# Tidying of semaphore declarations, a schedule list and the PE row-turning branch in the fused conv and attention kernel

A Trainium2 kernel in raw Bass, reviewed for correctness before it was run.

## The reference

~~~python
import math
import jax, jax.numpy as jnp
from jax import lax
import numpy as np
D_MODEL = 1024
BATCH = 1
SEQ = 1024
DEPTH = 2
DEC_BATCH = 8
DEC_SEQ = 4
PAST_LEN = 1024
PAGE_SIZE = 128
N_MIXERS = 2
EXPAND = 2
BRANCH_W = EXPAND * D_MODEL
CONV_WIDTH = 31
HEAD_DIM = 64
VAL_DIM = 2 * HEAD_DIM
N_HEADS = BRANCH_W // VAL_DIM
N_KV_HEADS = N_HEADS // 4
GROUP = N_HEADS // N_KV_HEADS
Q_W = N_HEADS * 2 * HEAD_DIM
KV_W = N_KV_HEADS * 2 * HEAD_DIM
ROT_DIM = HEAD_DIM // 4
ROPE_THETA = 500000.0
BLOCK_Q = 128
RMS_EPS = 1e-6
LN_EPS = 1e-5
SCALE = HEAD_DIM ** -0.5
N_CONV_LAYERS = (DEPTH + N_MIXERS - 1) // N_MIXERS
N_ATTN_LAYERS = DEPTH // N_MIXERS
kernel_name = 'hybrid_conformer_conv_diff_attn_step'
def rmsnorm(x, g, eps=RMS_EPS):
    xf = x.astype(jnp.float32)
    y = xf * lax.rsqrt(jnp.mean(xf * xf, axis=-1, keepdims=True) + eps)
    return (y * g.astype(jnp.float32)).astype(x.dtype)
def layernorm(x, g, b, eps=LN_EPS):
    xf = x.astype(jnp.float32)
    mu = jnp.mean(xf, axis=-1, keepdims=True)
    xc = xf - mu
    y = xc * lax.rsqrt(jnp.mean(xc * xc, axis=-1, keepdims=True) + eps)
    return (y * g.astype(jnp.float32) + b.astype(jnp.float32)).astype(x.dtype)
def conv_mixer(h, prev, w_in, dw_w, dw_b, ln_g, ln_b, w_out):
    z = jnp.einsum('ntd,de->nte', h, w_in)
    a, b, gate = jnp.split(z, 3, axis=-1)
    u = a * jax.nn.sigmoid(b)
    u_pad = jnp.concatenate([prev.astype(u.dtype), u], axis=1)
    c = lax.conv_general_dilated(u_pad, dw_w[:, None, :].astype(u.dtype), (1,), 'VALID',
                                 dimension_numbers=('NWC', 'WIO', 'NWC'),
                                 feature_group_count=BRANCH_W) + dw_b
    c = jax.nn.silu(layernorm(c, ln_g, ln_b))
    y = jnp.einsum('nte,ed->ntd', c * jax.nn.silu(gate), w_out)
    return y, u_pad[:, -(CONV_WIDTH - 1):]
def rope(x, pos):
    half = ROT_DIM // 2
    inv_freq = ROPE_THETA ** (-jnp.arange(half, dtype=jnp.float32) / half)
    ang = pos.astype(jnp.float32)[:, None] * inv_freq[None, :]
    cos = jnp.cos(ang)[:, None, None, :]
    sin = jnp.sin(ang)[:, None, None, :]
    xr = x[..., :ROT_DIM].astype(jnp.float32)
    x1, x2 = xr[..., :half], xr[..., half:]
    rot = jnp.concatenate([x1 * cos - x2 * sin, x2 * cos + x1 * sin], axis=-1).astype(x.dtype)
    return jnp.concatenate([rot, x[..., ROT_DIM:]], axis=-1)
def diff_lambda(lq1, lk1, lq2, lk2, lam_init):
    f = lambda a, b: jnp.exp(jnp.sum(a.astype(jnp.float32) * b.astype(jnp.float32)))
    return f(lq1, lk1) - f(lq2, lk2) + lam_init
def attn_project(h, pos, w_in):
    n, t = h.shape[:2]
    z = jnp.einsum('ntd,de->nte', h, w_in)
    q, k, v, gate = jnp.split(z, [Q_W, Q_W + KV_W, Q_W + 2 * KV_W], axis=-1)
    q = rope(q.reshape(n, t, N_HEADS, 2, HEAD_DIM), pos).reshape(n, t, N_KV_HEADS, GROUP, 2, HEAD_DIM)
    k = rope(k.reshape(n, t, N_KV_HEADS, 2, HEAD_DIM), pos)
    v = v.reshape(n, t, N_KV_HEADS, VAL_DIM)
    return q, k, v, gate
def diff_attend(q, k, v, q_pos, k_pos, lam):
    s = jnp.einsum('ntkgch,nskch->nkgcts', q, k, preferred_element_type=jnp.float32) * SCALE
    mask = k_pos[None, :] <= q_pos[:, None]
    s = jnp.where(mask, s, -jnp.inf)
    p = jax.nn.softmax(s, axis=-1)
    a = p[:, :, :, 0] - lam * p[:, :, :, 1]
    return jnp.einsum('nkgts,nskv->ntkgv', a, v.astype(jnp.float32))
def attn_output(o, gate, subln_g, lam_init, w_out):
    n, t = gate.shape[:2]
    o = rmsnorm(o, subln_g) * (1.0 - lam_init)
    o = o.reshape(n, t, BRANCH_W).astype(gate.dtype)
    return jnp.einsum('nte,ed->ntd', o * jax.nn.silu(gate), w_out)
def attn_prompt(h, w_in, lam, subln_g, lam_init, w_out):
    n, t = h.shape[:2]
    pos = jnp.arange(t, dtype=jnp.int32)
    q, k, v, gate = attn_project(h, pos, w_in)
    nb = t // BLOCK_Q
    qb = jnp.moveaxis(q.reshape((n, nb, BLOCK_Q) + q.shape[2:]), 1, 0)
    pb = pos.reshape(nb, BLOCK_Q)
    o = lax.map(lambda qp: diff_attend(qp[0], k, v, qp[1], pos, lam), (qb, pb))
    o = jnp.moveaxis(o, 0, 1).reshape((n, t) + o.shape[3:])
    y = attn_output(o, gate, subln_g, lam_init, w_out)
    return y, k.reshape(n, t, N_KV_HEADS, 2 * HEAD_DIM), v
def attn_sample(h, k_pages, v_pages, page_table, w_in, lam, subln_g, lam_init, w_out):
    n, t = h.shape[:2]
    past = page_table.shape[1] * PAGE_SIZE
    pos = past + jnp.arange(t, dtype=jnp.int32)
    q, k, v, gate = attn_project(h, pos, w_in)
    k_past = k_pages[page_table].reshape(n, past, N_KV_HEADS, 2, HEAD_DIM).astype(k.dtype)
    v_past = v_pages[page_table].reshape(n, past, N_KV_HEADS, VAL_DIM).astype(v.dtype)
    k_all = jnp.concatenate([k_past, k], axis=1)
    v_all = jnp.concatenate([v_past, v], axis=1)
    k_pos = jnp.arange(past + t, dtype=jnp.int32)
    o = diff_attend(q, k_all, v_all, pos, k_pos, lam)
    y = attn_output(o, gate, subln_g, lam_init, w_out)
    return y, k.reshape(n, t, N_KV_HEADS, 2 * HEAD_DIM), v
def setup_inputs(seed: int = 0) -> dict:
    key = jax.random.key(seed)
    ks = jax.random.split(key, 24)
    f32 = jnp.float32
    nrm = lambda k, shape, s: s * jax.random.normal(k, shape, f32)
    n_pages = PAST_LEN // PAGE_SIZE
    n_phys = (DEC_BATCH * n_pages * 5) // 4
    page_table = jax.random.permutation(ks[5], n_phys)[:DEC_BATCH * n_pages]
    page_table = page_table.reshape(DEC_BATCH, n_pages).astype(jnp.int32)
    return {
        'x_prompt': nrm(ks[0], (BATCH, SEQ, D_MODEL), 1.0),
        'x_sample': nrm(ks[1], (DEC_BATCH, DEC_SEQ, D_MODEL), 1.0),
        'state_conv': nrm(ks[2], (N_CONV_LAYERS, DEC_BATCH, CONV_WIDTH - 1, BRANCH_W), 0.5),
        'cache_k': nrm(ks[3], (N_ATTN_LAYERS, n_phys, PAGE_SIZE, N_KV_HEADS, 2 * HEAD_DIM), 1.0),
        'cache_v': nrm(ks[4], (N_ATTN_LAYERS, n_phys, PAGE_SIZE, N_KV_HEADS, VAL_DIM), 1.0),
        'page_table': page_table,
        'norm_g': 1.0 + nrm(ks[6], (DEPTH, D_MODEL), 0.02),
        'final_norm_g': 1.0 + nrm(ks[7], (D_MODEL,), 0.02),
        'conv_w_in': nrm(ks[8], (N_CONV_LAYERS, D_MODEL, 3 * BRANCH_W), D_MODEL ** -0.5),
        'conv_dw_w': nrm(ks[9], (N_CONV_LAYERS, CONV_WIDTH, BRANCH_W), CONV_WIDTH ** -0.5),
        'conv_dw_b': nrm(ks[10], (N_CONV_LAYERS, BRANCH_W), 0.01),
        'conv_ln_g': 1.0 + nrm(ks[11], (N_CONV_LAYERS, BRANCH_W), 0.02),
        'conv_ln_b': nrm(ks[12], (N_CONV_LAYERS, BRANCH_W), 0.01),
        'conv_w_out': nrm(ks[13], (N_CONV_LAYERS, BRANCH_W, D_MODEL), BRANCH_W ** -0.5),
        'attn_w_in': nrm(ks[14], (N_ATTN_LAYERS, D_MODEL, Q_W + 2 * KV_W + BRANCH_W), D_MODEL ** -0.5),
        'attn_lambda_q1': nrm(ks[15], (N_ATTN_LAYERS, HEAD_DIM), 0.1),
        'attn_lambda_k1': nrm(ks[16], (N_ATTN_LAYERS, HEAD_DIM), 0.1),
        'attn_lambda_q2': nrm(ks[17], (N_ATTN_LAYERS, HEAD_DIM), 0.1),
        'attn_lambda_k2': nrm(ks[18], (N_ATTN_LAYERS, HEAD_DIM), 0.1),
        'attn_subln_g': 1.0 + nrm(ks[19], (N_ATTN_LAYERS, VAL_DIM), 0.02),
        'attn_w_out': nrm(ks[20], (N_ATTN_LAYERS, BRANCH_W, D_MODEL), BRANCH_W ** -0.5),
    }
def reference(x_prompt, x_sample, state_conv, cache_k, cache_v, page_table, norm_g, final_norm_g,
              conv_w_in, conv_dw_w, conv_dw_b, conv_ln_g, conv_ln_b, conv_w_out,
              attn_w_in, attn_lambda_q1, attn_lambda_k1, attn_lambda_q2, attn_lambda_k2,
              attn_subln_g, attn_w_out):
    yp, ys = x_prompt, x_sample
    conv_p, conv_s, k_p, v_p, k_s, v_s = [], [], [], [], [], []
    for i in range(DEPTH):
        j = i // N_MIXERS
        hp = rmsnorm(yp, norm_g[i])
        hs = rmsnorm(ys, norm_g[i])
        if i % N_MIXERS == 0:
            cw = (conv_w_in[j], conv_dw_w[j], conv_dw_b[j], conv_ln_g[j], conv_ln_b[j], conv_w_out[j])
            zeros = jnp.zeros((hp.shape[0], CONV_WIDTH - 1, BRANCH_W), hp.dtype)
            op, sp = conv_mixer(hp, zeros, *cw)
            os_, ss = conv_mixer(hs, state_conv[j], *cw)
            conv_p.append(sp)
            conv_s.append(ss)
        else:
            lam_init = 0.8 - 0.6 * math.exp(-0.3 * i)
            lam = diff_lambda(attn_lambda_q1[j], attn_lambda_k1[j], attn_lambda_q2[j], attn_lambda_k2[j], lam_init)
            op, kp, vp = attn_prompt(hp, attn_w_in[j], lam, attn_subln_g[j], lam_init, attn_w_out[j])
            os_, kq, vq = attn_sample(hs, cache_k[j], cache_v[j], page_table, attn_w_in[j], lam,
                                      attn_subln_g[j], lam_init, attn_w_out[j])
            k_p.append(kp)
            v_p.append(vp)
            k_s.append(kq)
            v_s.append(vq)
        yp = yp + op
        ys = ys + os_
    y_prompt = rmsnorm(yp, final_norm_g)
    y_sample = rmsnorm(ys, final_norm_g)
    return (y_prompt, y_sample, jnp.stack(conv_p), jnp.stack(conv_s),
            jnp.stack(k_p), jnp.stack(v_p), jnp.stack(k_s), jnp.stack(v_s))
_drawn_inputs = setup_inputs
def setup_inputs(seed=0):
    import zlib
    import numpy as np
    out = dict(_drawn_inputs(seed))
    spreads = {}
    factors = {'final_norm_g': 2.861,
     'conv_dw_b': 6.337,
     'conv_ln_g': 5.872,
     'conv_ln_b': 8.0,
     'attn_lambda_q1': 2.691,
     'attn_lambda_k1': 3.695,
     'attn_lambda_q2': 2.873,
     'attn_lambda_k2': 5.814,
     'attn_subln_g': 8.0}
    for name, (base, spread) in spreads.items():
        noise = np.random.default_rng([zlib.crc32(name.encode()), seed]).standard_normal(out[name].shape)
        drawn = base * np.exp(spread * noise) if base else spread * noise
        out[name] = __import__('jax').numpy.asarray(drawn.astype(out[name].dtype))
    for name, factor in factors.items():
        out[name] = (out[name] * factor).astype(out[name].dtype)
    return out
~~~

## The kernel before

This version passed the check below.

Parts that the change does not touch are left out, as marked.

~~~python
from contextlib import ExitStack
import math
import numpy as np
import concourse.bass as bass
from concourse import mybir
F32 = mybir.dt.float32
F32R = mybir.dt.float32r
I32 = mybir.dt.int32
ALU = mybir.AluOpType
ACT = mybir.ActivationFunctionType
AX = mybir.AxisListType
P = 128
D = 1024
KD = D // P
NP_TOK, NB, NT = 1024, 8, 4
NS_TOK = NB * NT
T = NP_TOK + NS_TOK
CH = T // 3
E = 2048
JT = E // P
TAPS = 31
PAD = TAPS - 1
WIN = PAD + NT
NG, GH = 4, 4
HD, VD = 64, 128
ROT = HD // 4
THETA = 500000.0
PAST, PAGE = 1024, 128
PAGES = PAST // PAGE
QT = NP_TOK // P
SCALE = HD ** -0.5
RMS_EPS, LN_EPS = 1e-6, 1e-5
LAM_INIT = 0.8 - 0.6 * math.exp(-0.3)
MASKED = -float(2 ** 100)
C_NG1, C_NG2, C_FNG, C_DWB, C_LNG, C_LNB, C_SUB, N_COLS = 0, 8, 16, 24, 40, 56, 72, 73
U_CONV, U_COUT, U_ATT, U_AOUT, N_UNITS = 0, 48, 64, 104, 120
POOL_TAPS = 10
POOL_FIRST = 4
# ... lines 39 to 51 left out
def host_constants():
    pos = np.concatenate([np.arange(NP_TOK), np.tile(PAST + np.arange(NT), NB)]).astype(np.float32)
    half = ROT // 2
    inv = np.float32(THETA) ** (-np.arange(half, dtype=np.float32) / np.float32(half))
    ang = pos[None, :] * inv[:, None].astype(np.float32)
    cos, sin = np.ones((P, T), np.float32), np.zeros((P, T), np.float32)
    swap = np.zeros((P, P), np.float32)
# ... lines 59 to 64 left out
    t = np.arange(P)
    causal = np.where(t[None, :] <= t[:, None], 0.0, MASKED).astype(np.float32)
    g, c, h, s = np.meshgrid(np.arange(NG), np.arange(2), np.arange(GH), np.arange(NT), indexing="ij")
    g, c, h, s = (v.reshape(-1) for v in (g, c, h, s))
    newmask = np.where(np.arange(NT)[None, :] <= s[:, None], 0.0, MASKED).astype(np.float32)
    rows = np.zeros((P, NG * GH * NT), np.float32)
    rows[np.arange(P), (g * GH + h) * NT + s] = 1.0
# ... lines 72 to 74 left out
N_SMALL = 3 * P + NG * GH * NT + NT + 2
def build(nc, a, o):
    ctx = ExitStack()
    with ctx:
        def sem(name):
            return ctx.enter_context(nc.semaphore(name))
        base = (nc.sbuf_base + 31) // 32 * 32
        cursor = [base]
        def place(name, shape, dt=F32, at=None):
            size = (int(np.prod(shape[1:])) * 4 + 31) // 32 * 32
            if at is None:
                at = cursor
            t = nc.alloc_sbuf_tensor_at(name, list(shape), dt, offset=at[0])
            at[0] += size
            return t
# ... lines 90 to 105 left out
        wlo = [place(f"w_lo{s}", [P, KD, P], F32R) for s in range(2)]
        SLOT = 4 * T
        slots0 = cursor[0]
        assert slots0 + 46 * SLOT <= 229344, slots0
        def slot(n):
            return [slots0 + n * SLOT]
        ps = nc.alloc_psum_tensor("ps", [P, 8, 512], F32)
        def pset(s):
            return ps[:, 3 * s:3 * s + 3, 0:CH]
        def chunks(ap):
            return ap.rearrange("p (c n) -> p c n", c=3)
        Hhi = place("Hhi", [P, KD, T], F32R, slot(0))
        Hlo = place("Hlo", [P, KD, T], F32R, slot(8))
        Ghi = place("Ghi", [P, JT, T], F32R, slot(0))
        C = place("C", [P, JT, T], F32, slot(16))
        Glo = place("Glo", [P, JT, T], F32R, slot(16))
        Y = place("Y", [P, KD, T], F32, slot(32))
        xres = [place(f"xres{s}", [P, T], F32, slot(40 + s)) for s in range(2)]
        ssum = place("ssum", [P, T], F32, slot(42))
        sq = place("sq", [P, T], F32, slot(43))
        csum = place("csum", [P, T], F32, slot(45))
        def scratch(name, shape):
            return nc.dram_tensor(name, shape, F32, kind="Internal").ap()
        res_d = [scratch("res0", [P, KD, T]), scratch("res1", [P, KD, T])]
        gate_d = [scratch("gate0", [JT, P, T]), scratch("gate1", [JT, P, T])]
        rstd_d = scratch("rstd_heads", [JT, NP_TOK])
        q_d = scratch("q_rot", [JT, P, T])
        k_d = scratch("k_rot", [NG, P, T])
        raw_in = [sem("raw_in0"), sem("raw_in1")]
        w_hi, w_lo, w_used = sem("w_hi"), sem("w_lo"), sem("w_used")
        act_step, dve_step, pool_step = Count(sem("act_step")), Count(sem("dve_step")), Count(sem("pool_step"))
        w_cin = a["conv_w_in"][0].rearrange("(k p) e -> p k e", p=P)
        w_cout = a["conv_w_out"][0].rearrange("(f k p) e -> f p k e", p=P, f=2)
        w_ain = a["attn_w_in"][0].rearrange("(k p) e -> p k e", p=P)
        w_aout = a["attn_w_out"][0].rearrange("(f k p) e -> f p k e", p=P, f=2)
        def conv_src(col, kind):
            return w_cin[:, :, bass.ds(col + (E, 0, 2 * E)[kind], P)]
        def out_src(w, pair, q):
            return w[q // 2][:, :, bass.ds((pair * 2 + q % 2) * P, P)]
        ATT_ORDER = list(range(16)) + list(range(16, 24)) + list(range(24, 40))
        def att_src(u):
            return w_ain[:, :, bass.ds(u * P, P)]
        def load_unit(sp, n, s, src):
            sp.wait_ge(w_lo, n - 1)
            sp.dma_start(raw[s][:, :, :], src).then_inc(raw_in[s], 16)
        def make_hi(act, n, s, turn, reused=True):
            act.wait_ge(raw_in[s], turn * 16)
            if reused:
                act.wait_ge(w_used, n - 1)
            act.activation(whi[s][:, :, :], raw[s][:, :, :], ACT.Copy).then_inc(w_hi, 1)
        def make_lo(pool, n, s):
            pool.wait_ge(w_hi, n + 1)
            pool.tensor_tensor(wlo[s][:, :, :], raw[s][:, :, :], whi[s][:, :, :].bitcast(F32),
                               ALU.subtract).then_inc(w_lo, 1)
        def unit(pe, n, s, dst, rhs_hi, rhs_lo, start=True, stop=True, before_chunk=None):
            pe.wait_ge(w_lo, n + 1)
            for c in range(3):
                if before_chunk:
                    before_chunk(c)
                for k in range(KD):
                    for w, r in ((whi[s], rhs_hi), (whi[s], rhs_lo), (wlo[s], rhs_hi)):
                        mm = pe.matmul(ps[:, 3 * dst + c, 0:CH], w[:, k, :], r(k)[:, c * CH:(c + 1) * CH],
                                       start=start and k == 0 and w is whi[s] and r is rhs_hi,
                                       stop=stop and k == KD - 1 and w is wlo[s])
            mm.then_inc(w_used, 1)
        def h_hi(k):
            return Hhi[:, k, :]
        def h_lo(k):
            return Hlo[:, k, :]
        NXT = QT + 1
# ... lines 176 to 182 left out
        def spread(pe, cols9, bank, p0=P - NS_TOK):
            for t in range(NXT):
                n = tok_rows(t)
                a0 = p0 if n < P else 0
                k = P if a0 == P - n else n
                mm = pe.matmul(ps[:, bank + t // 4, (t % 4) * P:(t % 4) * P + n],
                               cols9[0:k, t:t + 1].to_broadcast([k, P]), ident[0:k, a0:a0 + n],
# ... lines 190 to 195 left out
        class Norm:
# ... lines 197 to 199 left out
            BY_DVE = (0, 3, 6)
            GATED_BY_DVE = (11, 13, 15)
# ... lines 202 to 215 left out
        def norm_add(pool, nm, k, first):
            pool.wait_ge(nm.sq_ready, nm.t - KD + k + 1)
            if first:
                pool.tensor_scalar(ssum[:, :], sq[:, :], 1.0, 1.0, ALU.mult, ALU.mult).then_inc(nm.sum_ready, 1)
            else:
                pool.wait_ge(nm.sum_ready, nm.sums + k)
                pool.tensor_tensor(ssum[:, :], ssum[:, :], sq[:, :], ALU.add).then_inc(nm.sum_ready, 1)
# ... lines 223 to 285 left out
        with nc.Block() as block:
# ... lines 287 to 333 left out
            def _(act):
                for t in range(NXT):
# ... lines 336 to 340 left out
                    if t >= 1:
                        act.wait_ge(act_step.sem, act_step.now())
                    act.activation(sq[0:n, 0:D], xin[0:n, t, :], ACT.Square, accum_out=ncol[0:n, t:t + 1]
                                   ).then_inc(act_step.sem, act_step.up())
                act.wait_ge(cols_turned, 1)
                act.activation(cols[:, :], ps[:, 6, 0:N_COLS], ACT.Copy).then_inc(cols_ready, 1)
# ... lines 347 to 351 left out
                act.wait_ge(setup, 3)
                act.wait_ge(act_step.sem, act_step.now())
                act.activation(ncol[:, 0:QT], ncol[:, 0:QT], ACT.Sqrt, scale=1.0 / D, bias=eps_rms)
                act.activation(ncol[0:NS_TOK, QT:NXT], ncol[0:NS_TOK, QT:NXT], ACT.Sqrt, scale=1.0 / D,
# ... lines 356 to 359 left out
            def _(dve):
# ... lines 361 to 380 left out
                for i in range(2):
                    dve.tensor_scalar(lams[0:1, 4 + i:5 + i], lams[0:1, 6:7], -LAM_INIT, None, ALU.add
                                      ).then_inc(dve_step.sem, dve_step.up())
                dve.wait_ge(dve_step.sem, dve_step.now())
# ... lines 385 to 387 left out
                dve.wait_ge(cols_ready, 1)
                dve.tensor_scalar(subg, cols[:, C_SUB:C_SUB + 1], 1.0 - LAM_INIT, None, ALU.mult
                                  ).then_inc(dve_step.sem, dve_step.up())
                dve.wait_ge(small_in, 16)
                dve.wait_ge(dve_step.sem, dve_step.now())
                dve.scalar_tensor_tensor(out=rowcoef, in0=cc[:, 1:2], scalar=neglam, in1=cc[:, 0:1],
                                         op0=ALU.mult, op1=ALU.add).then_inc(dve_step.sem, dve_step.up())
                dve.wait_ge(Norm.std_ready, 1)
                dve.reciprocal(ncol[:, 0:QT], ncol[:, 0:QT])
                dve.reciprocal(ncol[0:NS_TOK, QT:NXT], ncol[0:NS_TOK, QT:NXT]).then_inc(Norm.rstd_ready, 1)
            @block.gpsimd
            def _(pool):
                for n in range(2):
                    make_lo(pool, n, n % 2)
        at = slot(32)
        U = [place(f"U{s}", [P, NP_TOK + P], F32, at) for s in range(2)]
        sigb = place("sigb", [P, T], F32, at)
        odd = place("odd", [P, NP_TOK], F32, at)
        pacc = place("pool_acc", [P, NP_TOK], F32, at)
        prod = [place(f"prod{s}", [P, NP_TOK], F32, at) for s in range(2)]
        sg = [place(f"sg{s}", [P, T], F32, at) for s in range(2)]
        smp = place("smp", [P, NB, NT, TAPS], F32, slot(46))
        win = place("win", [P, NB, WIN], F32, at)
        stin = [place(f"st_in{s}", [P - 8, 2, P], F32, [slot(31)[0] + s * 8 * P]) for s in range(2)]
        stout = place("st_out", [PAD + NS_TOK, E], F32, at)
        assert at[0] <= slot(45)[0]
        SR = NB * PAD // 2
        st_src = a["state_conv"][0].rearrange("b r c -> (b r) c").rearrange("(h p) c -> p h c", p=SR)
        sig_done, u_done, sg_done = sem("sig_done"), sem("u_done"), sem("sg_done")
        st_loaded = [sem("st_loaded0"), sem("st_loaded1")]
        st_turned, win_state, win_ready, smp_read = sem("st_turned"), sem("win_state"), sem("win_ready"), sem("smp_read")
        prod_ready, prod_free, pacc_ready, merged = sem("prod_ready"), sem("prod_free"), sem("pacc_ready"), sem("merged")
        u_turned, stout_ready = sem("u_turned"), sem("stout_ready")
        sg_out = [sem("sg_out0"), sem("sg_out1")]
        st_out = sem("st_out")
        keep_out = sem("keep_out")
        DVE_TAPS = list(range(POOL_TAPS, TAPS))
        win_ap = win[:, :, :]
        part_step = win_ap.ap[0][0]
        windows = bass.AP(win_ap.tensor, win_ap.offset, [[part_step, P], [WIN, NB], [1, NT], [1, TAPS]])
        with nc.Block() as block:
            @block.sync
            def _(sp):
                for s in range(2):
                    sp.dma_start(stin[s][0:SR, :, :], st_src[:, :, s * P:(s + 1) * P]).then_inc(st_loaded[s], 16)
                sp.dma_start(o["conv_state_sample"][0, :, 0:PAD - NT, :], a["state_conv"][0, :, NT:PAD, :]
                             ).then_inc(keep_out, 16)
                def spill(i, s):
                    sp.wait_ge(sg_done, 2 * i + s + 1)
                    sp.dma_start(gate_d[0][2 * i + s], sg[s][:, :]).then_inc(sg_out[s], 16)
                def body(i, last=False):
                    col = i * 2 * P if last else sp.snap(i * 2 * P)
                    for m in range(2, 8):
                        if last and m >= 6:
                            src = out_src(w_cout, 0, m - 6)
                        else:
                            src = conv_src(col + m // 3 * P, m % 3)
                        load_unit(sp, 6 * i + m, m % 2, src)
                        if m in (3, 7) and not last:
                            s = m // 4
                            sp.wait_ge(st_turned, 2 * i + s + 1)
                            sp.dma_start(stin[s][0:SR, :, :], st_src[:, :, bass.ds((2 * i + 2 + s) * P, P)]
                                         ).then_inc(st_loaded[s], 16)
# ... lines 451 to 465 left out
            def _(pe):
                with pe.Fori(0, JT // 2) as i:
                    for s in range(2):
                        j = 2 * i + s
                        pe.wait_ge(st_loaded[s], 16 * (i + 1))
                        pe.wait_ge(win_state, j)
                        for h in range(2):
                            mm = pe.transpose(ps[:, 6, h * SR:(h + 1) * SR], stin[s][0:SR, h, :], ident[0:SR, 0:SR])
                        mm.then_inc(st_turned, 1)
                        n, e = 6 * i + 3 * s, s
                        pe.wait_ge(u_done, j)
# ... lines 477 to 486 left out
            def _(act):
                norm_act(act, norms[0])
                with act.Fori(0, JT // 2) as i:
                    for s in range(2):
                        j, n, e = 2 * i + s, 6 * i + 3 * s, s
                        def products(lo, hi):
                            for q in range(lo, hi):
                                r = s * POOL_TAPS + q
                                act.wait_ge(prod_free, i * 2 * POOL_TAPS + r + 1)
                                act.activation(prod[r % 2][:, :], U[s][:, q:q + NP_TOK], ACT.Copy,
                                               scale=dww[:, bass.ds(j, 1), q]).then_inc(prod_ready, 1)
                        make_hi(act, n + 2, e, 3 * i + (3 * s + 2) // 2 + 1)
                        act.wait_ge(w_used, n + 1)
                        act.wait_ge(u_done, j)
                        act.activation(chunks(sigb[:, :]), pset(e), ACT.Sigmoid).then_inc(sig_done, 1)
                        act.wait_ge(st_turned, j + 1)
                        act.wait_ge(smp_read, j)
                        act.activation(win[:, :, 0:PAD], ps[:, 6, 0:NB * PAD].rearrange("p (b r) -> p b r", b=NB),
                                       ACT.Copy).then_inc(win_state, 1)
                        make_hi(act, n + 3, 1 - e, 3 * i + (3 * s + 3) // 2 + 1)
                        act.wait_ge(u_done, j + 1)
# ... lines 508 to 514 left out
            def _(pool):
                norm_pool(pool, norms[0])
                pool.sem_inc(prod_free, 2)
                with pool.Fori(0, JT // 2) as i:
                    for s in range(2):
                        j, n, e = 2 * i + s, 6 * i + 3 * s, s
                        def adds(lo, hi):
                            for q in range(max(lo, 1), hi):
                                r = i * 2 * POOL_TAPS + s * POOL_TAPS + q
                                pool.wait_ge(prod_ready, r + 1)
                                if q == 1:
                                    pool.wait_ge(merged, j)
                                    pool.tensor_tensor(pacc[:, :], prod[0][:, :], prod[1][:, :], ALU.add
                                                       ).then_inc(prod_free, 2)
                                else:
                                    pool.wait_ge(prod_free, r + 2)
                                    pool.tensor_tensor(pacc[:, :], pacc[:, :], prod[q % 2][:, :], ALU.add
                                                       ).then_inc(prod_free, 1)
                        make_lo(pool, n + 2, e)
                        make_lo(pool, n + 3, 1 - e)
# ... lines 535 to 538 left out
            def _(dve):
# ... lines 540 to 547 left out
                with dve.Fori(0, JT // 2) as i:
                    dve_step.enter(i, 0, 2 * per_tile)
                    for s in range(2):
# ... lines 551 to 559 left out
                        dve.tensor_copy(win[:, :, PAD:WIN], U[s][:, PAD + NP_TOK:PAD + T].rearrange(
                            "p (b t) -> p b t", b=NB)).then_inc(dve_step.sem, dve_step.up())
                        dve.wait_ge(win_state, j + 1)
                        dve.wait_ge(dve_step.sem, dve_step.now())
                        w_j = dww[:, bass.ds(j, 1), :].rearrange("p o (x k) -> p (o x) k", x=1)
                        dve.tensor_tensor(smp[:, :, :, :].rearrange("p b t k -> p (b t) k"),
                                          windows.rearrange("p b t k -> p b t k"),
                                          w_j.to_broadcast([P, NS_TOK, TAPS]), ALU.mult).then_inc(smp_read, 1)
                        dve.wait_ge(smp_read, j + 1)
                        dve.tensor_reduce(c_s, smp[:, :, :, :].rearrange("p b t k -> p (b t) k"), AX.X, ALU.add
                                          ).then_inc(dve_step.sem, dve_step.up())
                        dve.wait_ge(dve_step.sem, dve_step.now())
                        bias = cols[:, bass.ds(j + C_DWB, 1)]
                        dve.tensor_scalar(c_s, c_s, bias, None, ALU.add).then_inc(dve_step.sem, dve_step.up())
                        for q, k in enumerate(DVE_TAPS):
                            tgt = odd[:, :] if q % 2 else c_p
# ... lines 576 to 591 left out
                        dve.wait_ge(dve_step.sem, dve_step.now())
                        dve.wait_ge(prod_free, 2 * i * POOL_TAPS + (s + 1) * POOL_TAPS + 2)
                        dve.tensor_tensor(c_p, c_p, pacc[:, :], ALU.add).then_inc(merged, 1)
                        dve.wait_ge(merged, j + 1)
                        dve.tensor_tensor(csum[:, :], csum[:, :], c_all, ALU.add
                                          ).then_inc(dve_step.sem, dve_step.up())
# ... lines 598 to 776 left out
                        dve.tensor_tensor(tt[(j - 2) % 8][:, :], tt[(j - 2) % 8][:, :], sgl[(j - 2) % 4][:, :],
                                          ALU.mult).then_inc(p_ready, 1)
                for j in Norm.GATED_BY_DVE:
                    gated_lo(dve, j)
                out_proj_dve(dve, outp[0], U_COUT)
                norm_rstd(dve, norms[1])
            @block.gpsimd
            def _(pool):
                with pool.Fori(0, JT // 8) as i:
                    for s in range(4):
                        pool.wait_ge(lsq_ready, 8 * i + 2 * s + 2)
                        pool.tensor_tensor(lsq[2 * s][:, :], lsq[2 * s][:, :], lsq[2 * s + 1][:, :], ALU.add
                                           ).then_inc(lpair_ready, 1)
                for j in range(JT):
                    if j not in Norm.GATED_BY_DVE:
                        gated_lo(pool, j)
                out_proj_pool(pool, norms[1], U_COUT, True)
        cos = place("cos", [P, T], F32, slot(16))
        sin = place("sin", [P, T], F32, slot(17))
        qs = [place(f"qs{s}", [P, T], F32, slot(18 + s)) for s in range(2)]
        qc = [place(f"qc{s}", [P, T], F32, slot(20 + s)) for s in range(2)]
        qr = [place(f"qr{s}", [P, T], F32, slot(22 + s)) for s in range(2)]
        sga = [place(f"sga{s}", [P, T], F32, slot(24 + s)) for s in range(2)]
        at = slot(26)
        rows = [place(f"rows{s}", [P, NXT, P], F32, at) for s in range(2)]
        rsn = [place(f"rsn{s}", [P, T], F32, at) for s in range(2)]
        tab_in = sem("tab_in")
        qs_ready, qc_ready, swapped, rs_ready, qr_ready = (sem(x) for x in (
            "qs_ready", "qc_ready", "swapped", "rs_ready", "qr_ready"))
        qr_out = [sem("qr_out0"), sem("qr_out1")]
        rows_turned, rows_ready, rows_free = sem("rows_turned"), sem("rows_ready"), sem("rows_free")
        rows_out = [sem("rows_out0"), sem("rows_out1")]
        sga_done = sem("sga_done")
        sga_out = [sem("sga_out0"), sem("sga_out1")]
        NR = JT + NG
        NQK = JT + 2 * NG
        def row_dst(kind, g, sample):
            t = o[("k_rows" if kind == 0 else "v_rows") + ("_sample" if sample else "_prompt")]
            if sample:
                return t[0].rearrange("b t g e -> (b t) g e")[:, g, :]
            return t[0, 0].rearrange("(n p) g e -> p n g e", p=P)[:, :, g, :]
        def spill_gate(sp, i, s):
            sp.wait_ge(sga_done, 2 * i + s + 1)
            sp.dma_start(gate_d[1][2 * i + s], sga[s][:, :]).then_inc(sga_out[s], 16)
        def out_rows(sp, v):
            s, kind, g = v % 2, (v - JT) // NG, (v - JT) % NG
            sp.wait_ge(rows_ready, 3 * (v - JT + 1))
            sp.dma_start(row_dst(kind, g, False), rows[s][:, 0:QT, :]).then_inc(rows_out[s], 16)
            sp.dma_start(row_dst(kind, g, True), rows[s][0:NS_TOK, QT, :]).then_inc(rows_out[s], 16)
        def swap_mm(pe, u, s):
            pe.wait_ge(qs_ready, u + 1)
            pe.wait_ge(rs_ready, u)
            for c, b in enumerate((6, 7, 3 * s + 2)):
                mm = pe.matmul(ps[:, b, 0:CH], swap, qs[s][:, c * CH:(c + 1) * CH], start=True, stop=True)
            mm.then_inc(swapped, 1)
        def turn_rows_last(pe, v):
            s = v % 2
            pe.wait_ge(qs_ready, v + 1)
            pe.wait_ge(rows_ready, 3 * (v - JT))
            for t in range(QT):
                mm = pe.transpose(ps[:, 6 + t // 4, (t % 4) * P:(t % 4 + 1) * P], qs[s][:, t * P:(t + 1) * P], ident)
                if t % 4 == 3:
                    mm.then_inc(rows_turned, 1)
            pe.wait_ge(rows_ready, 3 * (v - JT) + 1)
            pe.transpose(ps[0:NS_TOK, 6, 0:P], qs[s][:, NP_TOK:T], ident).then_inc(rows_turned, 1)
        def rows_evac(act, v, last=False):
            s = v % 2
            if v - JT >= 2:
                act.wait_ge(rows_out[s], 32 * ((v - JT) // 2))
            for part in range(3):
                act.wait_ge(rows_turned, 3 * (v - JT) + part + 1)
                if part < 2:
                    act.activation(rows[s][:, 4 * part:4 * part + 4, :],
                                   ps[:, 6 + part, :].rearrange("p (t e) -> p t e", t=4), ACT.Copy
                                   ).then_inc(rows_ready, 1)
                else:
                    b = 6 if last else 3 * (1 - s) + 1
                    act.activation(rows[s][0:NS_TOK, QT, :], ps[0:NS_TOK, b, 0:P], ACT.Copy
                                   ).then_inc(rows_ready, 1)
        OG = place("OG", [P, JT, T], F32, slot(16))
        kraw = place("kraw", [P, NP_TOK], F32, slot(32))
# ... lines 858 to 873 left out
        p1 = [place(f"p1_{s}", [P, NP_TOK], F32, [raw_at[s]]) for s in range(2)]
        p0 = [place(f"p0_{s}", [P, NP_TOK], F32, slot(46) if s == 3 else at) for s in range(4)]
        assert at[0] <= slot(16)[0] and slot(46)[0] + 4 * NP_TOK <= 229344
        kraw_in, vraw_in = sem("kraw_in"), sem("vraw_in")
# ... lines 878 to 906 left out
        with nc.Block() as block:
            @block.sync
            def _(sp):
# ... lines 910 to 917 left out
                for u in range(JT, NQK):
# ... lines 919 to 924 left out
                    if v >= JT:
                        out_rows(sp, v)
                for u in range(NQK, NQK + 2):
                    load_unit(sp, U_ATT + u + 2, u % 2, att_src(u + 2))
                    out_rows(sp, u - 2)
                def gate(i, last):
                    for s in range(2):
                        if not last:
                            load_unit(sp, U_ATT + NQK + 2 * i + s + 2, s, att_src(NQK + 2 * i + s + 2))
                        else:
                            load_unit(sp, U_ATT + NQK + 2 * i + s + 2, s, out_src(w_aout, 0, s))
                    for s in range(2):
                        spill_gate(sp, i, s)
# ... lines 938 to 952 left out
            def _(pe):
# ... lines 954 to 964 left out
                with pe.Fori(1, JT // 2) as i:
                    for s in range(2):
                        u = 2 * i + s
                        proj(u, s)
                        swap_mm(pe, u - 1, 1 - s)
                def turn_rows(v):
                    s = v % 2
                    src = qr[s] if v < NR else qs[s]
                    if v < NR:
                        pe.wait_ge(qr_ready, v + 1)
                        pe.wait_ge(rs_ready, v + 1)
                    else:
                        pe.wait_ge(qs_ready, v + 1)
                        pe.wait_ge(rs_ready, min(v, NR))
                    pe.wait_ge(rows_ready, 3 * (v - JT))
                    for t in range(QT):
                        mm = pe.transpose(ps[:, 6 + t // 4, (t % 4) * P:(t % 4 + 1) * P],
                                          src[:, t * P:(t + 1) * P], ident)
                        if t % 4 == 3:
                            mm.then_inc(rows_turned, 1)
                    b = 3 * (1 - s) + 1
                    pe.wait_ge(qs_ready, v + 2)
                    pe.transpose(ps[0:NS_TOK, b, 0:P], src[:, NP_TOK:T], ident).then_inc(rows_turned, 1)
                for u in range(JT, NQK + 2):
                    s = u % 2
                    def before(c, u=u):
                        if c == 0:
                            pe.wait_ge(qs_ready, min(u - 1, NQK))
                        if c == 1 and u - 3 >= JT:
                            pe.wait_ge(rows_ready, 3 * (u - 3 - JT + 1))
                        if c == 2:
                            pe.wait_ge(rs_ready, min(u - 1, NR))
                    unit(pe, U_ATT + u, s, s, h_hi, h_lo, before_chunk=before)
                    if u - 2 >= JT:
                        turn_rows(u - 2) if u - 1 < NQK else None
                        if u - 1 < NQK:
                            pe.wait_ge(rows_ready, 3 * (u - 2 - JT) + 2)
                    if u - 1 < NR:
                        swap_mm(pe, u - 1, 1 - s)
                    if u == NQK:
                        turn_rows_last(pe, NQK - 1)
                with pe.Fori(1, JT // 2) as i:
                    for s in range(2):
                        u = NQK + 2 * i + s
                        pe.wait_ge(sga_done, 2 * i + s - 1)
                        unit(pe, U_ATT + u, s, s, h_hi, h_lo)
            @block.scalar
            def _(act):
                def copy_out(u, s, turn, first=False, scale=1.0):
                    act.wait_ge(w_used, U_ATT + u + 1)
                    make_hi(act, U_ATT + u + 2, s, turn)
                    if not first:
                        act.wait_ge(qr_ready, u - 1)
                    act.activation(chunks(qs[s][:, :]), pset(s), ACT.Copy, scale=scale).then_inc(qs_ready, 1)
                norm_act(act, norms[1])
                t0 = U_ATT // 2 + 2
                copy_out(0, 0, t0, True, SCALE)
                copy_out(1, 1, t0, True, SCALE)
                with act.Fori(1, JT // 2) as i:
                    for s in range(2):
                        copy_out(2 * i + s, s, t0 + i, scale=SCALE)
                for u in range(JT, NQK):
                    s = u % 2
                    act.wait_ge(w_used, U_ATT + u + 1)
                    make_hi(act, U_ATT + u + 2, s, t0 + u // 2)
                    act.wait_ge(qr_ready, min(u - 1, NR))
                    if u - 2 >= NR:
                        act.wait_ge(rows_turned, 3 * (u - 2 - JT + 1))
                    act.activation(chunks(qs[s][:, :]), pset(s), ACT.Copy).then_inc(qs_ready, 1)
                    if u - 2 >= JT:
                        rows_evac(act, u - 2)
                def silu(i, s, turn, u):
# ... lines 1037 to 1039 left out
                    act.activation(chunks(sga[s][:, :]), pset(s), ACT.Silu).then_inc(sga_done, 1)
                act.wait_ge(w_used, U_ATT + NQK + 1)
                rows_evac(act, NQK - 2)
                silu(0, 0, t0 + NQK // 2, NQK)
                rows_evac(act, NQK - 1, True)
                silu(0, 1, t0 + NQK // 2, NQK + 1)
                with act.Fori(1, JT // 2) as i:
                    for s in range(2):
                        silu(i, s, t0 + NQK // 2 + i, NQK + 2 * i + s)
                k_hi_first(act)
                q_hi_first(act)
            @block.gpsimd
            def _(pool):
# ... lines 1053 to 1065 left out
                for u in range(JT, NR):
                    rot(u, u % 2)
                with pool.Fori(NR // 2, (NQK + JT) // 2) as i:
                    for s in range(2):
                        make_lo(pool, U_ATT + 2 * i + s + 2, s)
                q_lo(pool, 0, 0)
            @block.vector
            def _(dve):
# ... lines 1074 to 1089 left out
                for u in range(JT, NR):
                    if u - 2 >= JT:
                        dve.wait_ge(rows_turned, 3 * (u - 2 - JT) + 3)
                    rot(u, u % 2, 16 * (u // 2))
                k_lo(dve, 0)
# ... lines 1095 to 1097 left out
        def page_number(sp, b, page):
            return sp.value_load(ptab[0:1, bass.ds(b * PAGES + page, 1)], min_val=0, max_val=n_phys - 1)
        def load_keys(sp, b, s, free=None):
            for page in range(PAGES):
                n = page_number(sp, b, page)
# ... lines 1103 to 1106 left out
        NX = GH * QT
        PRE = 12
        LAG = 2
        VALUES = {8: (0, (0,)), 9: (0, (1, 2, 3)), 10: (1, (0, 1)), 11: (1, (2, 3)), 12: (1, (4, 5)), 13: (1, (6, 7))}
        OUTPUTS, TOTALS, SUMS = {9: 0, 13: 1}, {10: 0, 14: 1}, {11: 0, 15: 1}
        NEW_VALUES = 6
        TAIL = max(SUMS) - QT + 1
# ... lines 1114 to 1124 left out
        with nc.Block() as block:
# ... lines 1126 to 1146 left out
            def _(pe):
# ... lines 1148 to 1182 left out
                def values(g, j, half, blocks):
                    nb = 4 + 4 * half
                    if blocks[0] == 0:
                        if half == 0:
                            pe.wait_ge(v_ready, g + j // GH + 1)
                        pe.wait_ge(lo_done, 12 * GH * g + 12 * j + (4 if half == 0 else 12))
                        if j >= 1:
                            pe.wait_ge(ssq_done, 2 * (GH * g + j - 1) + half + 1)
# ... lines 1191 to 1404 left out
        JOIN_AFTER = 2
        with nc.Block() as block:
            @block.sync
            def _(sp):
                def load_values(b, s, free=None):
                    for page in range(PAGES):
                        n = page_number(sp, b, page)
# ... lines 1412 to 1443 left out
            def _(pe):
# ... lines 1445 to 1456 left out
                def score(b, g):
                    for half in range(2):
                        pe.wait_ge(kev_act if half == 0 else kev_dve, NG * b + g + 1)
                        pe.matmul(ps[:, half, :], Qz[:, g, :], kT[:, g % 2, 512 * half:512 * half + 512],
                                  start=g == 0, stop=g == NG - 1)
                    pe.matmul(ps[:, 2, 0:NT], Qz[:, g, :], knew[:, g, bass.ds(NT * b, NT)],
                              start=g == 0, stop=g == NG - 1).then_inc(ds_done, 1)
                def join(b):
# ... lines 1465 to 1469 left out
                    pe.matmul(ps[0:NT, 7, 64:128], pd[:, PAST:PAST + NT], zc[:, :], start=True, stop=True
                              ).then_inc(at_turned, 1)
                def scores(b, s, i, before=None, last=None):
                    pe.wait_ge(keys_in[s], 16 * PAGES * (i + 1))
                    turn_pages(b, s, 0)
# ... lines 1475 to 1521 left out
            def _(act):
# ... lines 1523 to 1540 left out
                def chosen_out(b):
                    act.wait_ge(sel_done, b + 1)
                    act.activation(OG[:, :, bass.ds(NP_TOK + NT * b, NT)],
                                   ps[:, 7, 0:64].rearrange("p (h t) -> p h t", t=NT), ACT.Copy).then_inc(do_ready, 1)
                def sequence(b, last=None):
                    for g in range(NG):
                        keys_out(b + 1, g)
# ... lines 1548 to 1572 left out
            def _(dve):
# ... lines 1574 to 1593 left out
                def softmax(b):
# ... lines 1595 to 1612 left out
                    dve.wait_ge(dve_step.sem, dve_step.now())
                    dve.tensor_scalar(zc[:, :], rowsel, st6[:, 7:8], None, ALU.mult).then_inc(zc_ready, 1)
                def joined_out(b):
                    dve.wait_ge(dpv_done, b)
# ... lines 1617 to 1739 left out
_INS = ["x_prompt", "x_sample", "state_conv", "cache_k", "cache_v", "page_table", "norm_g", "final_norm_g",
# ... lines 1741 to 1743 left out
_OUTS = [("y_prompt", (1, NP_TOK, D)), ("y_sample", (NB, NT, D)),
# ... lines 1745 to 1747 left out
def kernel(**inputs):
# ... lines 1749 to 1753 left out
    a = {name: nc.dram_tensor(name, x.shape, mybir.dt.from_np(x.dtype), kind="ExternalInput").ap()
         for name, x in arrays.items()}
    o = {name: nc.dram_tensor(name, shape, F32, kind="ExternalOutput").ap() for name, shape in _OUTS}
# ... lines 1757 to 1760 left out
~~~

## The change

The change drops names that no engine program needs: the counter `pool_step`, the semaphores `win_ready`, `pacc_ready` and `rows_free`, and the list `ATT_ORDER`. It also rewrites a conditional expression in the PE program of the attention projection, so that `turn_rows(u - 2)` and the wait after it share one `if`. The instruction streams should stay as they were, with four fewer semaphores held.

~~~diff
--- before.py
+++ after.py
@@ -132,18 +132,17 @@
         q_d = scratch("q_rot", [JT, P, T])
         k_d = scratch("k_rot", [NG, P, T])
         raw_in = [sem("raw_in0"), sem("raw_in1")]
         w_hi, w_lo, w_used = sem("w_hi"), sem("w_lo"), sem("w_used")
-        act_step, dve_step, pool_step = Count(sem("act_step")), Count(sem("dve_step")), Count(sem("pool_step"))
+        act_step, dve_step = Count(sem("act_step")), Count(sem("dve_step"))
         w_cin = a["conv_w_in"][0].rearrange("(k p) e -> p k e", p=P)
         w_cout = a["conv_w_out"][0].rearrange("(f k p) e -> f p k e", p=P, f=2)
         w_ain = a["attn_w_in"][0].rearrange("(k p) e -> p k e", p=P)
         w_aout = a["attn_w_out"][0].rearrange("(f k p) e -> f p k e", p=P, f=2)
         def conv_src(col, kind):
             return w_cin[:, :, bass.ds(col + (E, 0, 2 * E)[kind], P)]
         def out_src(w, pair, q):
             return w[q // 2][:, :, bass.ds((pair * 2 + q % 2) * P, P)]
-        ATT_ORDER = list(range(16)) + list(range(16, 24)) + list(range(24, 40))
         def att_src(u):
             return w_ain[:, :, bass.ds(u * P, P)]
         def load_unit(sp, n, s, src):
             sp.wait_ge(w_lo, n - 1)
@@ -414,10 +413,10 @@
         SR = NB * PAD // 2
         st_src = a["state_conv"][0].rearrange("b r c -> (b r) c").rearrange("(h p) c -> p h c", p=SR)
         sig_done, u_done, sg_done = sem("sig_done"), sem("u_done"), sem("sg_done")
         st_loaded = [sem("st_loaded0"), sem("st_loaded1")]
-        st_turned, win_state, win_ready, smp_read = sem("st_turned"), sem("win_state"), sem("win_ready"), sem("smp_read")
-        prod_ready, prod_free, pacc_ready, merged = sem("prod_ready"), sem("prod_free"), sem("pacc_ready"), sem("merged")
+        st_turned, win_state, smp_read = sem("st_turned"), sem("win_state"), sem("smp_read")
+        prod_ready, prod_free, merged = sem("prod_ready"), sem("prod_free"), sem("merged")
         u_turned, stout_ready = sem("u_turned"), sem("stout_ready")
         sg_out = [sem("sg_out0"), sem("sg_out1")]
         st_out = sem("st_out")
         keep_out = sem("keep_out")
@@ -803,9 +802,9 @@
         tab_in = sem("tab_in")
         qs_ready, qc_ready, swapped, rs_ready, qr_ready = (sem(x) for x in (
             "qs_ready", "qc_ready", "swapped", "rs_ready", "qr_ready"))
         qr_out = [sem("qr_out0"), sem("qr_out1")]
-        rows_turned, rows_ready, rows_free = sem("rows_turned"), sem("rows_ready"), sem("rows_free")
+        rows_turned, rows_ready = sem("rows_turned"), sem("rows_ready")
         rows_out = [sem("rows_out0"), sem("rows_out1")]
         sga_done = sem("sga_done")
         sga_out = [sem("sga_out0"), sem("sga_out1")]
         NR = JT + NG
@@ -995,10 +994,10 @@
                         if c == 2:
                             pe.wait_ge(rs_ready, min(u - 1, NR))
                     unit(pe, U_ATT + u, s, s, h_hi, h_lo, before_chunk=before)
                     if u - 2 >= JT:
-                        turn_rows(u - 2) if u - 1 < NQK else None
                         if u - 1 < NQK:
+                            turn_rows(u - 2)
                             pe.wait_ge(rows_ready, 3 * (u - 2 - JT) + 2)
                     if u - 1 < NR:
                         swap_mm(pe, u - 1, 1 - s)
                     if u == NQK:
~~~

## The check

The check is the build for the chip, then a run in the instruction-level simulator with its race detector on. The run must end, and the outputs must be finite and agree with the reference within bounds. The ways it can end:

A. it passes
B. a data race: two accesses to the same memory (SBUF, PSUM or DRAM) that nothing orders, a PSUM bank conflict among them
C. a semaphore race: a wait that different increments can meet, or an increment or clear that is not ordered with a wait and can change what the wait sees
D. deadlock or hang: instructions wait on each other for ever, whether the build finds the cycle, the simulator stops, or the run times out
E. NaN or inf turns up in an output or on the way
F. wrong values: finite, but they differ from the reference by more than the check allows
G. a read of memory that was never written or still holds another tile's data, or an access out of bounds
H. the build refuses the kernel: no space, an operand or instruction that the hardware rules do not allow, or a check of the builder such as low-precision accumulation
I. the chip stops the program with an error

## The review, before the run

**What changes in the emitted program.** There are two kinds of edit: declarations are removed, and one Python branch is regrouped. No buffer, offset, shape, dtype or matmul flag is edited. No wait or increment value changes.

**The PE branch.** The old code ran `turn_rows(u - 2) if u - 1 < NQK else None`, then `if u - 1 < NQK:` around the wait on `rows_ready`. The new code puts both under that one test, with the call before the wait. `u` is a Python int from `range(JT, NQK + 2)`, so the test is decided at build time.

With JT = 16, NR = 20 and NQK = 24, `u` runs 16 to 25:
- u = 16, 17: `u - 2 >= JT` is false, so nothing is emitted in either version.
- u = 18 to 24: `turn_rows(16)` to `turn_rows(22)`, each followed by the wait for `3 * (u - 2 - JT) + 2`. The order is the same as before.
- u = 25: `u - 1 = 24` is not below 24, so nothing is emitted in either version.
- Row 23 is still turned by `turn_rows_last(pe, NQK - 1)` at u = 24, which keeps its indentation outside the branch. `swap_mm` also keeps its own `if u - 1 < NR`.

**Counts.**
- `rows_turned` gets 3 per row over eight rows, 24 in all. `rows_evac` waits for at most 3·7 + 3 = 24.
- `rows_ready` also reaches 24, and `out_rows` waits for at most 3·8 = 24.
- At u = 25 the hook waits for `rows_ready` 3·(25−3−16+1) = 21. `rows_evac(act, NQK - 2)` supplies that after unit 24's `w_used`, and the transposes it needs were issued at u = 24. There is no cycle.
- `turn_rows(v)` waits for `qs_ready` v + 2 = u, the copy of unit u−1. That copy needs `rows_turned` only up to row u−3, which PE turned one trip earlier. There is no cycle.

**PSUM banks 6 and 7.** The transposes still follow `pe.wait_ge(rows_ready, 3 * (v - JT))`. The next `swap_mm` still follows the wait for the two evacuated parts. The sample transpose into bank `3 * (1 - s) + 1` is still freed by the hook at c == 1. All of these lines are untouched.

**Removed semaphores.** A lost ordering edge would need a wait or increment on one of them.
- `win`: the copy increments `dve_step`, the state half uses `win_state`, and the reuse uses `smp_read`. `win_ready` plays no part.
- `pacc`: Pool's adds step `prod_free`, DVE waits on `prod_free` for `2 * i * POOL_TAPS + (s + 1) * POOL_TAPS + 2`, and `merged` guards reuse. `pacc_ready` plays no part.
- `rows`: reuse is guarded by `rows_out[s]` in `rows_evac`. `rows_free` plays no part.
- Pool's chained sums use `nm.sum_ready` and `prod_free`. `pool_step` does not appear in any visible Pool program.
- `att_src(u)` indexes by `u` directly. `ATT_ORDER` was the identity over 0 to 39, so it could not have permuted anything.

**Resources.** Four fewer semaphores are taken from the 256 per NeuronCore that the Trainium skill's architecture page gives. Semaphore numbers may shift, but every use goes through the Python handle. SBUF and PSUM placement does not depend on semaphores.

**Numerics and uninitialised reads.** The operands and their order are identical, so the results should equal those of the passing version.

**Least trusted place.** The deserving suspect is a use of a removed name in a left-out stretch, for example `pool_step` in the `Norm` helpers or an `enter` call in a Pool loop. That would be a Python `NameError` at build. Each resource is already fully ordered by other semaphores in the visible code, and any use would have had to change in the diff. A leftover use is therefore unlikely.

Chances: A 96%, B 0.5%, C 0.5%, D 0.5%, E 0.2%, F 0.5%, G 0.3%, H 1.4%, I 0.1%.

Forecast: A

## The result

The version passed the check.

## Which parts matter

Each of these was run through the same check:

- the change without its part at lines 136 to 136 (from `act_step, dve_step, pool_step = Count(sem("act_step")), Count(sem("dve`) of the kernel before: passed the check
- the change without its part at lines 418 to 419 (from `st_turned, win_state, win_ready, smp_read = sem("st_turned"), sem("win`) of the kernel before: passed the check
- the change without its part at lines 807 to 807 (from `rows_turned, rows_ready, rows_free = sem("rows_turned"), sem("rows_rea`) of the kernel before: passed the check

## Why

**What the change is.** Three edits drop semaphore declarations, one drops the list `ATT_ORDER`, and one regroups a Python branch in the PE program of the attention projection. On the lines shown, no wait value, increment, buffer offset or matmul flag changes.

**The PE branch.** Of the edited lines, those of this branch are the ones that call engine methods. `u` comes from `for u in range(JT, NQK + 2)`, so the tests are settled at build time. With JT = 16 and NQK = 24, both versions call `turn_rows(u - 2)` for u = 18 to 24. Each call is followed by `pe.wait_ge(rows_ready, 3 * (u - 2 - JT) + 2)`. At u = 25, `u - 1 < NQK` is false and neither version emits anything from this branch. Row 23 is turned once, by `turn_rows_last(pe, NQK - 1)` at u = 24.

Two slips here would have hurt; neither was run.
- **Call outside the test.** At u = 25, `turn_rows(23)` would reach `pe.wait_ge(qs_ready, v + 2)` with the value 25. The Scalar lines shown raise `qs_ready` 24 times: 2 + 14 + 8. That wait could never be met.
- **Wait before the call.** In PE code order, the wait for `rows_ready` 2 at u = 18 would stand before PE's own transposes of row 16. The holder is Scalar's `rows_evac(act, 16)`, which needs `rows_turned` 1 from those transposes. PE would wait for Scalar and Scalar for PE.

**PSUM banks 6 and 7.** `pe.wait_ge(rows_ready, 3 * (v - JT))` holds the transposes until the previous row has been evacuated. The wait for two parts after the call holds the next `swap_mm`, which writes the same banks. Both stay in their old places.

**The removed semaphores.** On the lines shown, each resource their names point to has other guards.
- `win` is ordered by `win_state`, `dve_step` and `smp_read`.
- `pacc` is ordered by `prod_free` and `merged`.
- In `rows_evac`, a row staging buffer is refilled after `act.wait_ge(rows_out[s], 32 * ((v - JT) // 2))`.
- Pool's running sum uses `nm.sum_ready`.

If a line executed during the build had still used a removed name, the build would have ended with a Python `NameError`. The pass rules that out for every executed line, including those left out.

The shortened tuple assignments also have to match in number. They do: two names and two values, three and three, three and three, and two and two. A mismatch would have stopped the build.

**The list.** `att_src(u)` computes `u * P` itself, and `ATT_ORDER` was simply 0 to 39 in order.

**What the runs show.** The whole change passes. It also passes with the declaration of `pool_step` kept, with `win_ready` and `pacc_ready` kept, and with `rows_free` kept, one group at a time. The check therefore depends on none of these declarations, kept or dropped.

**What they do not settle.** The branch edit and the removal of `ATT_ORDER` were not taken out singly (not run). They are present in all four passing runs of the change, whole or partial, so they are shown harmless in company but not isolated. No run compares the emitted instructions of the two versions, so their identity rests on reading. Nothing shown measures speed.

## On a chip

No chip run is shown. On the lines printed, the waits, increments and memory accesses are those of the kernel before, so any chip-only risk should be the same in both versions. A PSUM bank collision, which the check also looks for under outcome B, is by the Trainium skill's page "PSUM — Partial Sum Buffer" reported by the chip as an error without stalling.

## The review in hindsight

The forecast was right. The deciding step was the walk of `u` from 16 to 25 with JT = 16 and NQK = 24. It showed that `turn_rows(u - 2)` and its wait are emitted on the same trips and in the same order as before, with `turn_rows_last` still taking row 23.

The second half was naming, for `win`, `pacc` and the row buffers, the semaphores that already order each of them. That showed the removed names were not needed on the visible lines. The review also named the right remaining risk, a leftover use that would raise `NameError` at build, and the pass closed it.

One small check went unstated: that each shortened tuple has as many names as values. A miscount would also have stopped the build, and the diff alone settles it.

## What to carry to other kernels

When a change only removes declarations, look for any wait, increment or call that still uses the name, and name the other semaphore that orders each resource the removed one might have guarded. Check that shortened tuple assignments still match in number. When a build-time branch around engine code is regrouped, write out the trips at both ends of the loop, and confirm that each call and its wait appear on the same trips and in the same order.
